# A change to a kernel

A Trainium2 kernel in raw Bass. Each change is traced through the code before it is run; then its result is given, and at the end why.

## The inputs

From the reference program:

~~~python
D_MODEL = 1024
BATCH = 1
SEQ = 256
DEPTH = 2
GRID_W = 64
CTX_LEN = 256
N_MIXERS = 2
N_SUB = 3
D_FF = 2816
MACARON_W = 0.5
NORM_EPS = 1e-6
GDN_DK = 128
GDN_DV = 128
GDN_HEADS = D_MODEL // GDN_DV
GDN_CONV = 5
GDN_CHUNK = 64
GDN_IN = 4 * D_MODEL + 4 * GDN_HEADS
DIFF_HD = 64
DIFF_VD = 2 * DIFF_HD
DIFF_HEADS = D_MODEL // DIFF_VD
DIFF_IN = 3 * D_MODEL
Q_BLOCK = 128
ROPE_BASE = 10000.0
N_GDN = (DEPTH + 1) // 2
N_DIFF = DEPTH // 2
kernel_name = 'hybrid_gdn_diffattn_macaron_dit'
F32 = jnp.float32
_drawn_inputs = setup_inputs
def setup_inputs(seed: int = 0) -> dict:
    key = jax.random.key(seed)
    ks = jax.random.split(key, 24)
    nrm = jax.random.normal
    D = D_MODEL
    dt = jnp.exp(jax.random.uniform(ks[12], (N_GDN, 2, GDN_HEADS), F32, math.log(1e-3), math.log(1e-1)))
    return {
        'x': nrm(ks[0], (BATCH, SEQ, D), F32),
        'c': nrm(ks[1], (BATCH, D), F32),
        'ctx': nrm(ks[2], (BATCH, CTX_LEN, D), F32),
        'c_ctx': nrm(ks[3], (D,), F32),
        'w_mod': nrm(ks[4], (DEPTH, D, N_SUB * 3 * D), F32) * (0.5 * D ** -0.5),
        'b_mod': nrm(ks[5], (DEPTH, N_SUB * 3 * D), F32) * 0.02,
        'norm_pre': 1.0 + 0.02 * nrm(ks[6], (DEPTH, N_SUB, D), F32),
        'norm_post': 1.0 + 0.02 * nrm(ks[7], (DEPTH, N_SUB, D), F32),
        'ffn_w_in': nrm(ks[8], (DEPTH, 2, D, 2 * D_FF), F32) * D ** -0.5,
        'ffn_w_out': nrm(ks[9], (DEPTH, 2, D_FF, D), F32) * D_FF ** -0.5,
        'gdn_w_in': nrm(ks[10], (N_GDN, D, GDN_IN), F32) * D ** -0.5,
        'gdn_conv': nrm(ks[11], (N_GDN, GDN_CONV, 3 * D), F32) * GDN_CONV ** -0.5,
        'gdn_A_log': jnp.log(jax.random.uniform(ks[13], (N_GDN, 2, GDN_HEADS), F32, 1.0, 16.0)),
        'gdn_dt_bias': dt + jnp.log(-jnp.expm1(-dt)),
        'gdn_o_gain': 1.0 + 0.02 * nrm(ks[14], (N_GDN, GDN_DV), F32),
        'gdn_w_out': nrm(ks[15], (N_GDN, D, D), F32) * D ** -0.5,
        'diff_w_in': nrm(ks[16], (N_DIFF, D, DIFF_IN), F32) * D ** -0.5,
        'diff_lambda': nrm(ks[17], (N_DIFF, 4, DIFF_HD), F32) * 0.1,
        'diff_subln': 1.0 + 0.02 * nrm(ks[18], (N_DIFF, DIFF_VD), F32),
        'diff_w_out': nrm(ks[19], (N_DIFF, D, D), F32) * D ** -0.5,
    }
def setup_inputs(seed=0):
    import zlib
    import numpy as np
    out = dict(_drawn_inputs(seed))
    spreads = {}
    factors = {'norm_pre': 4.066,
     'norm_post': 5.508,
     'gdn_o_gain': 8.0,
     'diff_lambda': 5.719,
     'diff_subln': 8.0}
    for name, (base, spread) in spreads.items():
        noise = np.random.default_rng([zlib.crc32(name.encode()), seed]).standard_normal(out[name].shape)
        drawn = base * np.exp(spread * noise) if base else spread * noise
        out[name] = __import__('jax').numpy.asarray(drawn.astype(out[name].dtype))
    for name, factor in factors.items():
        out[name] = (out[name] * factor).astype(out[name].dtype)
    return out
~~~

## The kernel

This version passes the check below. Parts that the changes do not touch are left out, as marked.

~~~python
import math
from contextlib import ExitStack, contextmanager
import numpy as np
import concourse.bass as bass
from concourse import mybir
F32 = mybir.dt.float32
ALU = mybir.AluOpType
ACT = mybir.ActivationFunctionType
AX_X = mybir.AxisListType.X
ds = bass.ds
P = 128
D = 1024
KC = D // P
LAT = 256
CTX = 256
TOK = CTX + LAT
# ... lines 17 to 20 left out
HEADS = 8
# ... lines 22 to 25 left out
NC = TOK // P
# ... lines 27 to 29 left out
LEVELS = [2, 4, 8, 16, 32, 64]
WALK = [[0, 1, 2, 3], [1, 0, 3, 2]]
N_SMALL = 9
SLOTS = 4
UNIT = FC * P
MSLOTS = 4
# ... lines 36 to 42 left out
def constant_blocks():
# ... lines 44 to 48 left out
    pair = (s // 2 == c // 2)
# ... lines 50 to 75 left out
class Steps:
    def __init__(self, eng, sem):
        self.eng, self.sem, self.n, self.i, self.stride = eng, sem, 0, None, 0
    def did(self, ins):
        ins.then_inc(self.sem, 1)
        self.n += 1
        return self.n + self.i * self.stride if self.i is not None else self.n
    def link(self, ins):
        self.eng.wait_ge(self.sem, self.did(ins))
    @contextmanager
    def loop(self, count, stride):
        with self.eng.Fori(0, count) as i:
            before = self.n
            self.i, self.stride = i, stride
            yield i
            assert self.n - before == stride, (self.n - before, stride)
        self.i, self.n = None, before + count * stride
SEMAPHORES = """
# ... lines 94 to 96 left out
 acc_done acc_freed silu_done scales_ready
 out_squared post_sum post_root
 x_squared square_summed pre_root h_ready
 act_steps dve_steps
# ... lines 101 to 107 stand in the diff
 lam_exp
 qk_fixed turned_back rotated scores_done max_done probs_done mixed_done a_turned a_copied
# ... lines 110 to 112 left out
def hybrid_backbone(nc, x, c, ctx_in, c_ctx, w_mod, b_mod, norm_pre, norm_post, ffn_w_in, ffn_w_out,
# ... lines 114 to 129 left out
    with ExitStack() as ctx:
        def sb(name, shape):
            return ctx.enter_context(nc.sbuf_tensor(name, shape, F32))
        S = {name: ctx.enter_context(nc.semaphore(name)) for name in SEMAPHORES}
        w_landed = [ctx.enter_context(nc.semaphore(f"w_landed{i}")) for i in range(SLOTS)]
        m_landed = [ctx.enter_context(nc.semaphore(f"m_landed{i}")) for i in range(MSLOTS)]
        bank = ctx.enter_context(nc.psum_tensor("bank", [P, 8, 512], F32))
# ... lines 137 to 139 left out
        big = sb("big", [P, 4 * KC, TOK])
        ring = sb("ring", [P, SLOTS, UNIT])
        mring = sb("mring", [P, MSLOTS, D])
# ... lines 143 to 150 left out
        pack_w = 5 * 2 * NC
        pack = sb("pack", [P, HEADS, pack_w])
# ... lines 153 to 155 left out
        eps_col = sb("eps_col", [P, 4])
        ROOM = 7464
        room = sb("room", [P, ROOM])
        class Carver:
            def __init__(self, area, size):
                self.area, self.size, self.at = area, size, 0
            def __call__(self, *shape):
                ap = self.area[:, self.at:self.at + int(np.prod(shape))]
                self.at += int(np.prod(shape))
                assert self.at <= self.size, (self.at, self.size)
                if len(shape) == 2:
                    ap = ap.rearrange("p (a b) -> p a b", a=shape[0])
                return ap
        def k_(name):
            at, n = places[name]
            return cst[:, at:at + n]
        ident, ones = k_("ident"), k_("ones")
        flat_big = big[:, :, :].rearrange("p a b -> p (a b)")
        flat_hs = hs[:, :, :].rearrange("p a b -> p (a b)")
        carve = Carver(room, ROOM)
# ... lines 176 to 178 left out
        carve = Carver(room, ROOM)
# ... lines 180 to 182 left out
        ab = carve(TOK)
        gate_t = carve(7, NC * 2 * HEADS)
# ... lines 185 to 209 stand in the diff
        qrot = carve(LAT)
        rtmp = carve(2, LAT)
# ... lines 212 to 217 left out
        rat = carve(LAT)
        lam_prod = amix[:, 0, 0:2 * HALF].rearrange("p (a b) -> p a b", a=2)
# ... lines 220 to 231 stand in the diff
        names = list(ROWS)
        b_mod_col = [prm[:, names.index(f"b_mod{l}"), :] for l in range(DEPTH)]
        norms_col = prm[:, names.index("norms"), :]
        conv_col = prm[:, names.index("conv"), :]
        cond_col = prm[:, names.index("cond"), :]
# ... lines 237 to 304 left out
        def _(pool):
            def mod_loads(l):
                with pool.Fori(0, 9) as v:
                    for k in range(KC):
                        pool.wait_ge(S["mod_started"], l * 9 * KC + v * KC + k + 1)
# ... lines 310 to 328 stand in the diff
                nc.gpsimd.tensor_copy(qraw[:, 0, :], big[:, ds(h, 1), 0:LAT]).then_inc(S["qk_fixed"], 1)
                nc.gpsimd.tensor_copy(qraw[:, 1, :], big[:, ds(h + KC, 1), CTX:TOK]).then_inc(S["qk_fixed"], 1)
                nc.gpsimd.tensor_copy(kall[:, 0:CTX], big[:, ds(h + KC, 1), 0:CTX]).then_inc(S["qk_fixed"], 1)
                nc.gpsimd.tensor_copy(vhead, v_rows[:, :, ds(h * P, P)]).then_inc(S["v_fixed"], 1)
        @block.tensor
        def _(pe):
            mm = nc.tensor.matmul
            turn = nc.tensor.transpose
            pe.wait_ge(S["consts_landed"], 16)
            pe.wait_ge(S["rows_landed"], N_SMALL * 16)
            for b, rows in enumerate(ROWS.values()):
                turn(bank[:, b, 0:rows], rows_in[0:rows, b, :], ident[0:rows, 0:rows]).then_inc(S["rows_turned"], 1)
# ... lines 341 to 382 left out
            for n, (kind, l, j) in enumerate(SUBS):
                u0, g0, c0, p0 = unit0[n], group0[n], lo(n), pre_lo(n)
# ... lines 385 to 390 left out
                if kind == "ffn":
                    def pair(i, a, fresh=False):
# ... lines 393 to 433 left out
                if kind == "gdn":
# ... lines 435 to 444 left out
                    pe.wait_ge(S["acc_freed"], ga + 1 + 4)
# ... lines 446 to 449 left out
                    for d in range(2):
                        mm(bank[:, 5, d * 32:(d + 1) * 32].rearrange("p (n h) -> p n h", n=NC), k_(f"incl{d}"),
# ... lines 452 to 540 stand in the diff
                        unit_wait(uo + r, uo + r)
                        for jj in range(2):
# ... lines 543 to 568 left out
                        def each(sem, per, k):
                            pe.wait_ge(S[sem], h * per + k)
# ... lines 571 to 610 left out
        def _(act):
            fn = nc.scalar.activation
            steps = Steps(act, S["act_steps"])
            def inv_root(dst, src, eps, scale):
                steps.link(fn(dst, src, ACT.Ln, bias=eps, scale=scale))
                return fn(dst, dst, ACT.Exp, scale=-0.5)
# ... lines 617 to 619 left out
            for n, (kind, l, j) in enumerate(SUBS):
                g0, c0, p0 = group0[n], lo(n), pre_lo(n)
# ... lines 622 to 639 left out
                if kind == "gdn":
# ... lines 641 to 651 left out
                    for q in range(KC):
                        g = g0 + 24 + q
                        act.wait_ge(S["acc_done"], g + 1)
                        fn(big[:, 3 * KC + q, :], bank[:, g % 4, :], ACT.Silu).then_inc(S["acc_freed"], 1)
                    g = g0 + 32
                    act.wait_ge(S["acc_done"], g + 1)
                    fn(ab[0:32, :], bank[0:32, g % 4, :], ACT.Copy).then_inc(S["acc_freed"], 1)
# ... lines 659 to 662 left out
                    steps.link(fn(gate_t[:, 1, :], gate_t[:, 1, :], ACT.Exp, scale=-1.0))
                    fn(gate_t[:, 1, :], gate_t[:, 1, :], ACT.Ln, bias=eps_col[:, 2:3])
                    fn(alog[:, :], alog[:, :], ACT.Exp).then_inc(S["a_exp"], 1)
# ... lines 666 to 706 stand in the diff
                        g = g0 + q
                        act.wait_ge(S["acc_done"], g + 1)
                        fn(big[:, q, 0:LAT], bank[:, g % 4, 0:LAT], ACT.Copy).then_inc(S["acc_freed"], 1)
                    for q in range(KC):
                        g = g0 + KC + q
                        act.wait_ge(S["acc_done"], g + 1)
                        fn(big[:, KC + q, :], bank[:, g % 4, :], ACT.Copy).then_inc(S["acc_freed"], 1)
                    for r in range(4):
                        for t in range(NC):
                            g = g0 + 16 + 4 * r + t
                            act.wait_ge(S["acc_done"], g + 1)
                            fn(v_rows[:, t, r * 256:(r + 1) * 256], bank[:, g % 4, 0:256], ACT.Copy).then_inc(S["acc_freed"], 1)
# ... lines 719 to 721 left out
                        def each(sem, per, k):
                            act.wait_ge(S[sem], h * per + k)
# ... lines 724 to 753 left out
        def _(dve):
# ... lines 755 to 782 left out
            for n, (kind, l, j) in enumerate(SUBS):
                g0, c0, p0 = group0[n], lo(n), pre_lo(n)
# ... lines 785 to 815 left out
                if kind == "gdn":
                    v_.memset(convp, 0.0).then_inc(S["pads_zeroed"], 1)
                    with steps.loop(3, KC * (TAPS - 1)) as i:
                        for q in range(KC):
                            dve.wait_ge(S["acc_freed"], g0 + 4 + i * KC + q + 1)
                            o = convs[:, q % 2, :].rearrange("p (s t) -> p s t", s=2)
                            def tap(t, i=i, q=q):
                                return conv_col[:, ds(i * KC + (t * 3 * KC + q), 1)]
                            steps.link(v_.tensor_scalar(o, conv_in[:, q % 2, :, 0:LAT], tap(0), None, ALU.mult))
                            for t in range(1, TAPS):
                                last = v_.scalar_tensor_tensor(o, conv_in[:, q % 2, :, t:t + LAT], tap(t), o, ALU.mult, ALU.add)
# ... lines 827 to 832 stand in the diff
                        return a.unsqueeze(1).to_broadcast([P, NC, 2 * HEADS])
                    dve.wait_ge(S["ab_turned"], 1)
                    dve.wait_ge(S["lam_landed"], 48)
                    steps.link(v_.tensor_tensor(by_token(0), bank[:, 4, 0:P].rearrange("p (n h) -> p n h", n=NC)[:, :, 0:16],
# ... lines 837 to 847 left out
                    v_.tensor_tensor(gate_t[:, 5, :], bank[:, 6, 0:64], gate_t[:, 6, :], ALU.subtract).then_inc(S["G_exp"], 1)
                    dve.wait_ge(S["b_sigmoid"], 1)
                    dve.wait_ge(S["G_exp"], 2)
                    for f, src in enumerate((2, 6, 3, 4, 5)):
                        for d in range(2):
# ... lines 853 to 943 stand in the diff
                    steps.link(v_.tensor_tensor(lam_prod[:, :, :], lp[:, :, 0, :], lp[:, :, 1, :], ALU.mult))
                    v_.tensor_reduce(lamv[:, 0:2], lam_prod[:, :, :], axis=AX_X, op=ALU.add).then_inc(S["lam_exp"], 1)
# ... lines 946 to 948 left out
                    v_.tensor_scalar(lamv[:, 6:7], cond_col[:, 17:18], 1.0 - LAM_INIT, None, ALU.mult
                                     ).then_inc(S["head_closed"], 1)
                    with steps.loop(HEADS, 2 + 4 + 2 * 3) as h:
                        def each(sem, per, k):
                            dve.wait_ge(S[sem], h * per + k)
# ... lines 954 to 1027 left out
~~~

## The check

Each version is built for the chip and then run in the instruction-level simulator with its race detector on. The run must end, and the outputs must be finite and agree with the reference within bounds. A version can fail by a data race, a semaphore race, a deadlock, NaN or inf, wrong values, a read of memory that it has not written, or a refusal by the build. The simulator fills memory that was never written with NaN and refuses most reads of bytes that still belong to an earlier tile.

## Change 1, to the kernel above

~~~diff
--- before.py
+++ after.py
@@ -101,7 +101,7 @@
  conv_done
  ab_turned b_sigmoid a_abs a_exp g_ready G_summed G_exp head_closed
  qk_squared v_fixed pack_fixed qk_sums qk_roots qk_normed kv_turned grams decays_spread
- kv_copied exps_done tail_done qdec_done kdec_done diffs_done decays_done masked_done m2_done
+ kv_copied exps_done tail_done qdec_done kdec_done diffs_done decays_done incl_done intra_done o_normed m2_done
  t_turned t_copied p1_done p1_masked ty_done ty_updated
  ks_done r_done v_done v_scaled o_done o_added s_done s_updated
  o_squared o_sum o_root
@@ -185,25 +185,30 @@
         carve = Carver(room, ROOM)
         qk_n = carve(2, TOK)
         vfix = carve(TOK)
-        vtok = carve(TOK)
         ktok = carve(TOK)
         ktail = carve(2, TOK)
         kdec = carve(2, TOK)
         qdec = carve(2, TOK)
-        intra = carve(2, TOK)
         state = carve(2, P)
         r0 = carve(2, P)
         vnew = carve(2, P)
-        hpack = carve(pack_w)
         osum = vfix
-        orin = ktok
+        vtok = [carve(TOK), ring[:, 0, KC * 256:KC * 256 + TOK]]
+        hpack = [carve(pack_w), ring[:, 1, KC * 256:KC * 256 + pack_w]]
+        orin = ring[:, 2, KC * 256:KC * 256 + TOK]
         carve = Carver(flat_hs, KC * TOK)
         expg = carve(2, TOK)
         m2t = carve(2, TOK)
         yy = carve(2, TOK)
         p1m = carve(2, TOK)
-        tt_ = expg
-        gt = yy
+        carve = Carver(mring[:, :, :].rearrange("p a b -> p (a b)"), MSLOTS * D)
+        sqk = carve(2, TOK)
+        tt_ = carve(2, TOK)
+        gt = carve(2, TOK)
+        intra_odd = carve(2, TOK)
+        carve = Carver(room, ROOM)
+        carve(7464 - 1024)
+        intra = [carve(2, TOK), intra_odd]
         carve = Carver(room, ROOM)
         qraw = carve(2, LAT)
         kall = carve(TOK)
@@ -220,12 +225,18 @@
         carve = Carver(flat_hs, KC * TOK)
         probs = carve(4, TOK)
         v_rows = flat_big[:, 2 * KC * TOK:3 * KC * TOK].rearrange("p (t d) -> p t d", t=NC)
+        def heads_of(loop, body):
+            with loop(HEADS // 2 - 1) as it:
+                for par in range(2):
+                    body(it * 2 + par, par, True)
+            body(HEADS - 2, 0, True)
+            body(HEADS - 1, 1, False)
         def chunks(a):
             return a.rearrange("p (n e) -> p n e", n=NC)
-        def per_token(f, d):
-            return hpack[:, (f * 2 + d) * NC:(f * 2 + d + 1) * NC].unsqueeze(2).to_broadcast([P, NC, P])
-        def col(f, d, t):
-            return hpack[:, (f * 2 + d) * NC + t:(f * 2 + d) * NC + t + 1]
+        def per_token(f, d, par):
+            return hpack[par][:, (f * 2 + d) * NC:(f * 2 + d + 1) * NC].unsqueeze(2).to_broadcast([P, NC, P])
+        def col(f, d, t, par):
+            return hpack[par][:, (f * 2 + d) * NC + t:(f * 2 + d) * NC + t + 1]
         rows_in = flat_big[:, 0:len(ROWS) * P].rearrange("p (a b) -> p a b", a=len(ROWS))
         x_in = flat_big[:, 1024:1024 + NC * D].rearrange("p (t d) -> p t d", t=NC)
         y_out = flat_big[:, 0:2 * D].rearrange("p (t d) -> p t d", t=2)
@@ -310,19 +321,45 @@
                         pool.dma_start(mring[:, k % MSLOTS, :], w_mod[l, k * P:(k + 1) * P, ds(v * D, D)]
                                        ).then_inc(m_landed[k % MSLOTS], 16)
             mod_loads(0)
-            with pool.Fori(0, HEADS) as h:
-                pool.wait_ge(S["head_closed"], h + 1)
-                nc.gpsimd.tensor_copy(vfix, big[:, ds(h + 2 * KC, 1), :]).then_inc(S["v_fixed"], 1)
-                nc.gpsimd.tensor_copy(hpack, pack[:, ds(h, 1), :]).then_inc(S["pack_fixed"], 1)
-                pool.wait_ge(S["pack_fixed"], h + 1)
-                pool.wait_ge(S["kv_copied"], h * 2 + 1)
+            def of(sem, n, per, k):
+                pool.wait_ge(S[sem], n * per + k)
+            def v_fix(n):
+                nc.gpsimd.tensor_copy(vfix, big[:, ds(n + 2 * KC, 1), :]).then_inc(S["v_fixed"], 1)
+            def incl_decays(n, par):
                 for d in range(2):
-                    nc.gpsimd.tensor_tensor(chunks(ktail[:, d, :]), chunks(ktok), per_token(4, d),
+                    of("decays_done", n, 2, d + 1)
+                    nc.gpsimd.tensor_tensor(chunks(intra[par][:, d, :]), chunks(gt[:, d, :]),
+                                            k_(f"incl{d}").unsqueeze(1).to_broadcast([P, NC, P]), ALU.mult
+                                            ).then_inc(S["incl_done"], 1)
+            def decayed_qk(n):
+                of("t_turned", n, 2, 2)
+                of("exps_done", n, 2, 2)
+                for d in range(2):
+                    nc.gpsimd.tensor_tensor(qdec[:, d, :], qk_n[:, 1, :], expg[:, d, :], ALU.mult).then_inc(S["qdec_done"], 1)
+                for d in range(2):
+                    nc.gpsimd.tensor_tensor(kdec[:, d, :], qk_n[:, 0, :], expg[:, d, :], ALU.mult).then_inc(S["kdec_done"], 1)
+            def one_head(h, par, more):
+                of("kv_copied", h, 2, 2)
+                of("pack_fixed", h, 1, 1)
+                for d in range(2):
+                    nc.gpsimd.tensor_tensor(chunks(ktail[:, d, :]), chunks(ktok), per_token(4, d, par),
                                             ALU.mult).then_inc(S["tail_done"], 1)
-                for d in range(2):
-                    pool.wait_ge(S["exps_done"], h * 2 + d + 1)
-                    nc.gpsimd.tensor_tensor(qdec[:, d, :], qk_n[:, 1, :], expg[:, d, :],
-                                            ALU.mult).then_inc(S["qdec_done"], 1)
+                if more:
+                    of("head_closed", h, 1, 1)
+                    v_fix(h + 1)
+                    incl_decays(h + 1, 1 - par)
+                    decayed_qk(h + 1)
+                of("o_root", h, 1, 1)
+                nc.gpsimd.tensor_tensor(osum, osum, orin, ALU.mult).then_inc(S["o_normed"], 1)
+                of("o_normed", h, 1, 1)
+                nc.gpsimd.tensor_tensor(big[:, ds(h + 2 * KC, 1), :], osum.unsqueeze(1), big[:, ds(h + 3 * KC, 1), :], ALU.mult
+                                        ).then_inc(S["head_closed"], 1)
+            pool.wait_ge(S["head_closed"], 1)
+            v_fix(0)
+            incl_decays(0, 0)
+            decayed_qk(0)
+            heads_of(lambda n: pool.Fori(0, n), one_head)
+            pool.wait_ge(S["head_closed"], HEADS + 1)
             mod_loads(1)
             with pool.Fori(0, HEADS) as h:
                 pool.wait_ge(S["head_closed"], h + (HEADS + 2))
@@ -452,89 +489,114 @@
                            gate_t[:, 2, :].rearrange("p (n h) -> p n h", n=NC)[:, :, d * HEADS:(d + 1) * HEADS],
                            start=True, stop=True)
                     mm(bank[:, 6, 0:64], ones, gate_t[:, 2, :], start=True, stop=True).then_inc(S["G_summed"], 1)
-                    with pe.Fori(0, HEADS) as h:
-                        def each(sem, per, k):
-                            pe.wait_ge(S[sem], h * per + k)
-                        each("head_closed", 1, 1)
-                        each("qk_squared", 2, 2)
-                        mm(bank[:, 0, :], ones, p1m[:, 0, :], start=True, stop=True)
-                        mm(bank[:, 1, :], ones, p1m[:, 1, :], start=True, stop=True).then_inc(S["qk_sums"], 1)
-                        each("pack_fixed", 1, 1)
+                    def of(sem, n, per, k):
+                        pe.wait_ge(S[sem], n * per + k)
+                    n_lev = len(LEVELS)
+                    ch = [slice(t * P, (t + 1) * P) for t in range(NC)]
+                    def qk_square_sums(n):
+                        of("qk_squared", n, 2, 2)
+                        for a in range(2):
+                            last = mm(bank[:, 6 + a, :], ones, sqk[:, a, :], start=True, stop=True)
+                        last.then_inc(S["qk_sums"], 1)
+                    def spread_decays(n, par):
+                        of("qk_roots", n, 2, 2)
+                        of("pack_fixed", n, 1, 1)
                         for d in range(2):
                             for t in range(NC):
-                                last = mm(bank[:, 6 + d, t * P:(t + 1) * P],
-                                          hpack[:, d * NC + t:d * NC + t + 1].to_broadcast([P, P]), k_(f"incl{d}"),
-                                          start=True, stop=True)
+                                last = mm(bank[:, 6 + d, ch[t]], hpack[par][:, d * NC + t:d * NC + t + 1].to_broadcast([P, P]),
+                                          k_(f"incl{d}"), start=True, stop=True)
                             last.then_inc(S["decays_spread"], 1)
-                        each("v_fixed", 1, 1)
+                    def turn_kv(n):
+                        of("diffs_done", n, 2, 2)
+                        of("exps_done", n, 2, 2)
+                        of("v_fixed", n, 1, 1)
                         for t in range(NC):
-                            turn(bank[:, 3, t * P:(t + 1) * P], vfix[:, t * P:(t + 1) * P], ident)
-                        each("qk_normed", 2, 2)
+                            turn(bank[:, 6, ch[t]], vfix[:, ch[t]], ident)
+                        of("qk_normed", n, 2, 2)
                         for t in range(NC):
-                            last = turn(bank[:, 2, t * P:(t + 1) * P], qk_n[:, 0, t * P:(t + 1) * P], ident)
+                            last = turn(bank[:, 7, ch[t]], qk_n[:, 0, ch[t]], ident)
                         last.then_inc(S["kv_turned"], 1)
+                    def grams(n):
+                        of("kv_copied", n, 2, 2)
                         for t in range(NC):
-                            last = mm(bank[:, 4 + t // 2, (t % 2) * 256:(t % 2) * 256 + 256].rearrange("p (a b) -> p a b", a=2),
-                                      qk_n[:, 0, t * P:(t + 1) * P], qk_n[:, :, t * P:(t + 1) * P], start=True, stop=True)
+                            last = mm(bank[:, 6 + t // 2, (t % 2) * 256:(t % 2) * 256 + 256].rearrange("p (a b) -> p a b", a=2),
+                                      qk_n[:, 0, ch[t]], qk_n[:, :, ch[t]], start=True, stop=True)
                         last.then_inc(S["grams"], 1)
-                        for d in range(2):
-                            each("m2_done", 2, d + 1)
-                            if d == 0:
-                                each("kv_copied", 2, 2)
+                    def first_t(n):
+                        for d in range(2):
+                            of("m2_done", n, 2, d + 1)
                             for t in range(NC):
-                                last = turn(bank[:, 2 + d, t * P:(t + 1) * P], yy[:, d, t * P:(t + 1) * P], ident)
+                                last = turn(bank[:, 4 + d, ch[t]], gt[:, d, ch[t]], ident)
                             last.then_inc(S["t_turned"], 1)
+                    def one_head(h, par, more):
                         for q, w in enumerate(LEVELS):
+                            y = yy if q else gt
                             for d in range(2):
                                 if q == 0:
-                                    each("t_copied", 2, d + 1)
+                                    of("t_copied", h, 2, d + 1)
                                 else:
-                                    each("ty_updated", 2 * len(LEVELS), 2 * (q - 1) + d + 1)
+                                    of("ty_updated", h, 2 * n_lev, 2 * (q - 1) + d + 1)
                                 for t in range(NC):
-                                    tc = slice(t * P, (t + 1) * P)
-                                    last = mm(bank[:, d, tc], m2t[:, d, tc], tt_[:, d, tc], start=True, stop=True)
+                                    last = mm(bank[:, d, ch[t]], m2t[:, d, ch[t]], tt_[:, d, ch[t]], start=True, stop=True)
                                 last.then_inc(S["p1_done"], 1)
+                            if more and q == 0:
+                                of("intra_done", h, 2, 2)
+                                qk_square_sums(h + 1)
+                            if more and q == 1:
+                                spread_decays(h + 1, 1 - par)
+                            if more and q == 4:
+                                turn_kv(h + 1)
                             for d in range(2):
-                                each("p1_masked", 2 * len(LEVELS), 2 * q + d + 1)
+                                of("p1_masked", h, 2 * n_lev, 2 * q + d + 1)
+                                if w != LEVELS[-1]:
+                                    for t in range(NC):
+                                        mm(bank[:, 2 + d, ch[t]], y[:, d, ch[t]], p1m[:, d, ch[t]], start=True, stop=True)
                                 for t in range(NC):
-                                    tc = slice(t * P, (t + 1) * P)
-                                    if w != LEVELS[-1]:
-                                        mm(bank[:, 2 + d, tc], yy[:, d, tc], p1m[:, d, tc], start=True, stop=True)
-                                for t in range(NC):
-                                    tc = slice(t * P, (t + 1) * P)
-                                    last = mm(bank[:, 4 + d, tc], p1m[:, d, tc], yy[:, d, tc], start=True, stop=True)
+                                    last = mm(bank[:, 4 + d, ch[t]], p1m[:, d, ch[t]], y[:, d, ch[t]], start=True, stop=True)
                                 last.then_inc(S["ty_done"], 1)
-                        each("kdec_done", 2, 2)
-                        each("qdec_done", 2, 2)
-                        each("tail_done", 2, 2)
+                        of("kdec_done", h, 2, 2)
+                        of("qdec_done", h, 2, 2)
+                        of("tail_done", h, 2, 2)
                         for st in range(NC):
+                            tc = [ch[WALK[d][st]] for d in range(2)]
                             for d in range(2):
-                                tc = slice(WALK[d][st] * P, (WALK[d][st] + 1) * P)
                                 if st:
-                                    each("s_updated", 6, 2 * (st - 1) + d + 1)
-                                    mm(bank[:, d, 0:P], kdec[:, d, tc], state[:, d, :], start=True, stop=True
+                                    of("s_updated", h, 6, 2 * (st - 1) + d + 1)
+                                    mm(bank[:, d, 0:P], kdec[:, d, tc[d]], state[:, d, :], start=True, stop=True
                                        ).then_inc(S["ks_done"], 1)
                             for d in range(2):
-                                tc = slice(WALK[d][st] * P, (WALK[d][st] + 1) * P)
                                 if st:
-                                    each("r_done", 6, 2 * (st - 1) + d + 1)
+                                    of("r_done", h, 6, 2 * (st - 1) + d + 1)
                                 else:
-                                    each("ty_updated", 2 * len(LEVELS), 2 * (len(LEVELS) - 1) + d + 1)
-                                mm(bank[:, 2 + d, 0:P], yy[:, d, tc], r0[:, d, :] if st else vtok[:, tc],
+                                    of("ty_updated", h, 2 * n_lev, 2 * (n_lev - 1) + d + 1)
+                                mm(bank[:, d, P:2 * P], yy[:, d, tc[d]], r0[:, d, :] if st else vtok[par][:, tc[d]],
                                    start=True, stop=True).then_inc(S["v_done"], 1)
+                            if more and st == 0:
+                                grams(h + 1)
                             for d in range(2):
-                                tc = slice(WALK[d][st] * P, (WALK[d][st] + 1) * P)
                                 if st:
-                                    each("o_added", 8, 2 * (st - 1) + d + 1)
-                                    mm(bank[:, 4 + d, 0:P], state[:, d, :], qdec[:, d, tc], start=True, stop=False)
-                                each("v_scaled", 8, 2 * st + d + 1)
+                                    of("o_added", h, 8, 2 * (st - 1) + d + 1)
+                                    mm(bank[:, 2 + d, 0:P], state[:, d, :], qdec[:, d, tc[d]], start=True, stop=False)
+                                of("v_scaled", h, 8, 2 * st + d + 1)
                                 if st < NC - 1:
-                                    mm(bank[:, 6 + d, 0:P], ktail[:, d, tc], vnew[:, d, :], start=True, stop=True
+                                    mm(bank[:, d, 2 * P:3 * P], ktail[:, d, tc[d]], vnew[:, d, :], start=True, stop=True
                                        ).then_inc(S["s_done"], 1)
-                                mm(bank[:, 4 + d, 0:P], vnew[:, d, :], intra[:, d, tc], start=(st == 0), stop=True
+                                if st == 0:
+                                    of("intra_done", h, 2, 2)
+                                mm(bank[:, 2 + d, 0:P], vnew[:, d, :], intra[par][:, d, tc[d]], start=(st == 0), stop=True
                                    ).then_inc(S["o_done"], 1)
-                        each("o_squared", 1, 1)
-                        mm(bank[:, 0, :], ones, orin, start=True, stop=True).then_inc(S["o_sum"], 1)
+                        if more:
+                            first_t(h + 1)
+                            of("intra_done", h + 1, 2, 2)
+                        of("o_squared", h, 1, 1)
+                        mm(bank[:, 6, :], ones, orin, start=True, stop=True).then_inc(S["o_sum"], 1)
+                    pe.wait_ge(S["head_closed"], 1)
+                    qk_square_sums(0)
+                    spread_decays(0, 0)
+                    turn_kv(0)
+                    grams(0)
+                    first_t(0)
+                    heads_of(lambda n: pe.Fori(0, n), one_head)
                     pe.wait_ge(S["head_closed"], HEADS + 1)
                     uo, go = u0 + 17, g0 + 33
                     for r in range(4):
@@ -666,41 +728,64 @@
                     act.wait_ge(S["G_exp"], 1)
                     fn(gate_t[:, 4, :], bank[:, 6, 0:64], ACT.Exp)
                     fn(gate_t[:, 5, :], gate_t[:, 5, :], ACT.Exp).then_inc(S["G_exp"], 1)
-                    with steps.loop(HEADS, 3) as h:
-                        def each(sem, per, k):
-                            act.wait_ge(S[sem], h * per + k)
-                        each("head_closed", 1, 1)
-                        fn(p1m[:, 0, :], big[:, ds(h, 1), :], ACT.Square).then_inc(S["qk_squared"], 1)
-                        fn(p1m[:, 1, :], big[:, ds(h + KC, 1), :], ACT.Square).then_inc(S["qk_squared"], 1)
-                        each("qk_sums", 1, 1)
-                        inv_root(intra[:, 0, :], bank[:, 0, :], eps_col[:, 1:2], float(P)).then_inc(S["qk_roots"], 1)
-                        inv_root(intra[:, 1, :], bank[:, 1, :], eps_col[:, 0:1], 1.0).then_inc(S["qk_roots"], 1)
-                        for d in range(2):
-                            each("decays_spread", 2, d + 1)
+                    def of(sem, n, per, k):
+                        act.wait_ge(S[sem], n * per + k)
+                    def qk_squares(n):
+                        for a in range(2):
+                            fn(sqk[:, a, :].unsqueeze(1), big[:, ds(n + a * KC, 1), :], ACT.Square).then_inc(S["qk_squared"], 1)
+                    def qk_roots(n):
+                        of("qk_sums", n, 1, 1)
+                        inv_root(sqk[:, 0, :], bank[:, 6, :], eps_col[:, 1:2], float(P)).then_inc(S["qk_roots"], 1)
+                        inv_root(sqk[:, 1, :], bank[:, 7, :], eps_col[:, 0:1], 1.0).then_inc(S["qk_roots"], 1)
+                    def exps(n):
+                        for d in range(2):
+                            of("decays_spread", n, 2, d + 1)
                             fn(expg[:, d, :], bank[:, 6 + d, :], ACT.Exp).then_inc(S["exps_done"], 1)
-                        each("kv_turned", 1, 1)
-                        fn(ktok, bank[:, 2, :], ACT.Copy).then_inc(S["kv_copied"], 1)
-                        fn(vtok, bank[:, 3, :], ACT.Copy).then_inc(S["kv_copied"], 1)
-                        for d in range(2):
-                            each("diffs_done", 2, d + 1)
+                    def decays(n, par):
+                        for d in range(2):
+                            of("diffs_done", n, 2, d + 1)
                             fn(gt[:, d, :], gt[:, d, :], ACT.Exp).then_inc(S["decays_done"], 1)
-                        for d in range(2):
-                            each("t_turned", 2, d + 1)
-                            if d == 0:
-                                each("kdec_done", 2, 2)
-                                each("qdec_done", 2, 2)
-                            fn(tt_[:, d, :], bank[:, 2 + d, :], ACT.Copy).then_inc(S["t_copied"], 1)
+                        of("kv_turned", n, 1, 1)
+                        fn(vtok[par], bank[:, 6, :], ACT.Copy).then_inc(S["kv_copied"], 1)
+                        fn(ktok, bank[:, 7, :], ACT.Copy).then_inc(S["kv_copied"], 1)
+                    def first_t(n):
+                        for d in range(2):
+                            of("t_turned", n, 2, d + 1)
+                            fn(tt_[:, d, :], bank[:, 4 + d, :], ACT.Copy).then_inc(S["t_copied"], 1)
+                    def one_head(h, par, more):
+                        if more:
+                            of("m2_done", h, 2, 2)
+                            qk_squares(h + 1)
+                            qk_roots(h + 1)
+                            of("kdec_done", h, 2, 2)
+                            of("tail_done", h, 2, 2)
+                            exps(h + 1)
+                            decays(h + 1, 1 - par)
                         for st in range(NC):
                             for d in range(2):
-                                t = WALK[d][st]
-                                each("v_done", 8, 2 * st + d + 1)
+                                of("v_done", h, 8, 2 * st + d + 1)
                                 if st:
-                                    each("o_done", 8, 2 * (st - 1) + d + 1)
-                                fn(vnew[:, d, :], bank[:, 2 + d, 0:P], ACT.Copy, scale=col(2, d, t)).then_inc(S["v_scaled"], 1)
-                        each("o_added", 8, 8)
+                                    of("o_done", h, 8, 2 * (st - 1) + d + 1)
+                                fn(vnew[:, d, :], bank[:, d, P:2 * P], ACT.Copy, scale=col(2, d, WALK[d][st], par)
+                                   ).then_inc(S["v_scaled"], 1)
+                        of("o_added", h, 8, 8)
+                        of("head_closed", h, 1, 1)
                         fn(orin, osum, ACT.Square).then_inc(S["o_squared"], 1)
-                        each("o_sum", 1, 1)
-                        inv_root(orin, bank[:, 0, :], eps_col[:, 0:1], 1.0 / P).then_inc(S["o_root"], 1)
+                        if more:
+                            first_t(h + 1)
+                        of("o_sum", h, 1, 1)
+                        inv_root(orin, bank[:, 6, :], eps_col[:, 0:1], 1.0 / P).then_inc(S["o_root"], 1)
+                    act.wait_ge(S["head_closed"], 1)
+                    qk_squares(0)
+                    qk_roots(0)
+                    exps(0)
+                    decays(0, 0)
+                    first_t(0)
+                    @contextmanager
+                    def pairs(n):
+                        with steps.loop(n, 2 * 3) as it:
+                            yield it
+                    heads_of(pairs, one_head)
                     go = g0 + 33
                 if kind == "diff":
                     for q in range(KC):
@@ -827,6 +912,9 @@
                                 if t < TAPS - 1:
                                     steps.link(last)
                             last.then_inc(S["conv_done"], 1)
+                    for q in range(KC):
+                        dve.wait_ge(S["acc_freed"], g0 + 24 + q + 1 + 4)
+                        v_.tensor_scalar(big[:, 3 * KC + q, :], big[:, 3 * KC + q, :], cond_col[:, 16:17], None, ALU.mult)
                     def by_token(a):
                         return gate_t[:, a, :].rearrange("p (n h) -> p n h", n=NC)
                     def over_tokens(a):
@@ -853,91 +941,134 @@
                             last = v_.tensor_copy(pack[:, :, (f * 2 + d) * NC:(f * 2 + d + 1) * NC],
                                                   gate_t[:, src, :].rearrange("p (n d h) -> p d h n", n=NC, d=2)[:, d])
                     last.then_inc(S["head_closed"], 1)
-                    with steps.loop(HEADS, 13) as h:
-                        def each(sem, per, k):
-                            dve.wait_ge(S[sem], h * per + k)
-                        def over_chunks(name):
-                            return k_(name).unsqueeze(1).to_broadcast([P, NC, P])
-                        each("qk_roots", 2, 2)
-                        v_.tensor_tensor(qk_n[:, 1, :].unsqueeze(1), big[:, ds(h, 1), :], intra[:, 0, :].unsqueeze(1), ALU.mult
+                    def of(sem, n, per, k):
+                        dve.wait_ge(S[sem], n * per + k)
+                    def over_chunks(name):
+                        return k_(name).unsqueeze(1).to_broadcast([P, NC, P])
+                    gram = bank[:, 6:8, :].rearrange("p b f -> p (b f)").rearrange("p (t a c) -> p t a c", t=NC, a=2)
+                    n_lev = len(LEVELS)
+                    taken = {}
+                    def fix_pack(n, par):
+                        v_.tensor_copy(hpack[par].unsqueeze(1), pack[:, ds(n, 1), :]).then_inc(S["pack_fixed"], 1)
+                    def norm_qk(n):
+                        of("qk_roots", n, 2, 2)
+                        v_.tensor_tensor(qk_n[:, 1, :].unsqueeze(1), big[:, ds(n, 1), :], sqk[:, 0, :].unsqueeze(1), ALU.mult
                                          ).then_inc(S["qk_normed"], 1)
-                        v_.tensor_tensor(qk_n[:, 0, :].unsqueeze(1), big[:, ds(h + KC, 1), :], intra[:, 1, :].unsqueeze(1), ALU.mult
+                        v_.tensor_tensor(qk_n[:, 0, :].unsqueeze(1), big[:, ds(n + KC, 1), :], sqk[:, 1, :].unsqueeze(1), ALU.mult
                                          ).then_inc(S["qk_normed"], 1)
-                        for d in range(2):
-                            each("exps_done", 2, d + 1)
-                            last = steps.did(v_.tensor_tensor(chunks(gt[:, d, :]), chunks(bank[:, 6 + d, :]),
-                                                              per_token(1, d), ALU.subtract))
-                        dve.wait_ge(steps.sem, last)
-                        for d in range(2):
+                    def subtract_g(n, par):
+                        of("pack_fixed", n, 1, 1)
+                        for d in range(2):
+                            of("exps_done", n, 2, d + 1)
+                            taken["g", d] = steps.did(v_.tensor_tensor(chunks(gt[:, d, :]), chunks(bank[:, 6 + d, :]),
+                                                                       per_token(1, d, par), ALU.subtract))
+                    def bound_g():
+                        for d in range(2):
+                            dve.wait_ge(steps.sem, taken["g", d])
                             v_.tensor_scalar(gt[:, d, :], gt[:, d, :], 0.0, None, ALU.min).then_inc(S["diffs_done"], 1)
-                        each("qk_normed", 2, 2)
-                        for d in range(2):
-                            v_.tensor_tensor(kdec[:, d, :], qk_n[:, 0, :], expg[:, d, :], ALU.mult).then_inc(S["kdec_done"], 1)
-                        for d in range(2):
-                            each("decays_done", 2, d + 1)
-                            steps.did(v_.tensor_tensor(chunks(p1m[:, d, :]), chunks(gt[:, d, :]), over_chunks(f"strict{d}"), ALU.mult))
-                            last = steps.did(v_.tensor_tensor(chunks(intra[:, d, :]), chunks(gt[:, d, :]), over_chunks(f"incl{d}"), ALU.mult))
-                        dve.wait_ge(steps.sem, last)
-                        for d in range(2):
-                            last = steps.did(v_.tensor_tensor(chunks(p1m[:, d, :]), chunks(p1m[:, d, :]), per_token(2, d), ALU.mult))
-                        each("grams", 1, 1)
-                        gram = bank[:, 4:6, :].rearrange("p b f -> p (b f)").rearrange("p (t a c) -> p t a c", t=NC, a=2)
-                        for d in range(2):
-                            v_.tensor_tensor(chunks(intra[:, d, :]), gram[:, :, 1, :], chunks(intra[:, d, :]), ALU.mult)
-                        dve.wait_ge(steps.sem, last)
-                        for d in range(2):
-                            last = steps.did(v_.tensor_tensor(chunks(m2t[:, d, :]), gram[:, :, 0, :], chunks(p1m[:, d, :]), ALU.mult))
-                        dve.wait_ge(steps.sem, last)
-                        for d in range(2):
-                            last = steps.did(v_.tensor_tensor(chunks(yy[:, d, :]), chunks(m2t[:, d, :]), over_chunks(f"pair{d}"), ALU.mult))
-                        dve.wait_ge(steps.sem, last)
-                        for d in range(2):
-                            v_.tensor_tensor(chunks(yy[:, d, :]), chunks(yy[:, d, :]), over_chunks("ident"), ALU.add
+                    def strict_decays(n):
+                        of("qk_normed", n, 2, 2)
+                        for d in range(2):
+                            of("decays_done", n, 2, d + 1)
+                            taken["strict", d] = steps.did(v_.tensor_tensor(chunks(sqk[:, d, :]), chunks(gt[:, d, :]),
+                                                                            over_chunks(f"strict{d}"), ALU.mult))
+                    def times_beta(par):
+                        for d in range(2):
+                            dve.wait_ge(steps.sem, taken["strict", d])
+                            taken["beta", d] = steps.did(v_.tensor_tensor(chunks(sqk[:, d, :]), chunks(sqk[:, d, :]),
+                                                                          per_token(2, d, par), ALU.mult))
+                    def make_m2(n):
+                        of("grams", n, 1, 1)
+                        for d in range(2):
+                            dve.wait_ge(steps.sem, taken["beta", d])
+                            taken["m2", d] = steps.did(v_.tensor_tensor(chunks(m2t[:, d, :]), gram[:, :, 0, :], chunks(sqk[:, d, :]), ALU.mult))
+                    def pair_m2(n):
+                        of("incl_done", n, 2, 2)
+                        for d in range(2):
+                            dve.wait_ge(steps.sem, taken["m2", d])
+                            taken["pair", d] = steps.did(v_.tensor_tensor(chunks(gt[:, d, :]), chunks(m2t[:, d, :]),
+                                                                          over_chunks(f"pair{d}"), ALU.mult))
+                    def first_y():
+                        for d in range(2):
+                            dve.wait_ge(steps.sem, taken["pair", d])
+                            v_.tensor_tensor(chunks(gt[:, d, :]), chunks(gt[:, d, :]), over_chunks("ident"), ALU.add
                                              ).then_inc(S["m2_done"], 1)
-                        n_lev = len(LEVELS)
+                    def make_intra(par):
+                        for d in range(2):
+                            v_.tensor_tensor(chunks(intra[par][:, d, :]), gram[:, :, 1, :], chunks(intra[par][:, d, :]), ALU.mult
+                                             ).then_inc(S["intra_done"], 1)
+                    def one_head(h, par, more):
+                        if more:
+                            fix_pack(h + 1, 1 - par)
                         for q, w in enumerate(LEVELS):
                             for d in range(2):
-                                each("p1_done", 2 * n_lev, 2 * q + d + 1)
+                                of("p1_done", h, 2 * n_lev, 2 * q + d + 1)
                                 v_.tensor_tensor(chunks(p1m[:, d, :]), chunks(bank[:, d, :]), over_chunks(f"lev{d}_{w}"),
                                                  ALU.mult).then_inc(S["p1_masked"], 1)
+                            if more and q == 1:
+                                of("kdec_done", h, 2, 2)
+                                norm_qk(h + 1)
+                            if more and q == 2:
+                                subtract_g(h + 1, 1 - par)
+                            if more and q == 3:
+                                bound_g()
+                            if more and q == 4:
+                                strict_decays(h + 1)
+                            if more and q == 5:
+                                times_beta(1 - par)
                             for d in range(2):
-                                each("ty_done", 2 * n_lev, 2 * q + d + 1)
+                                of("ty_done", h, 2 * n_lev, 2 * q + d + 1)
                                 if w != LEVELS[-1]:
                                     v_.tensor_tensor(tt_[:, d, :], tt_[:, d, :], bank[:, 2 + d, :], ALU.subtract)
-                                v_.tensor_tensor(yy[:, d, :], yy[:, d, :], bank[:, 4 + d, :], ALU.subtract
+                                v_.tensor_tensor(yy[:, d, :], (yy if q else gt)[:, d, :], bank[:, 4 + d, :], ALU.subtract
                                                  ).then_inc(S["ty_updated"], 1)
+                        of("head_closed", h, 1, 1)
                         for st in range(NC):
                             for d in range(2):
                                 if st:
                                     t = WALK[d][st]
-                                    each("ks_done", 6, 2 * (st - 1) + d + 1)
-                                    v_.tensor_tensor(r0[:, d, :], vtok[:, t * P:(t + 1) * P], bank[:, d, 0:P], ALU.subtract
+                                    of("ks_done", h, 6, 2 * (st - 1) + d + 1)
+                                    v_.tensor_tensor(r0[:, d, :], vtok[par][:, t * P:(t + 1) * P], bank[:, d, 0:P], ALU.subtract
                                                      ).then_inc(S["r_done"], 1)
                             if st < NC - 1:
                                 for d in range(2):
-                                    each("s_done", 6, 2 * st + d + 1)
+                                    of("s_done", h, 6, 2 * st + d + 1)
                                     if st == 0:
-                                        last = v_.tensor_copy(state[:, d, :], bank[:, 6 + d, 0:P])
+                                        last = v_.tensor_copy(state[:, d, :], bank[:, d, 2 * P:3 * P])
                                     else:
-                                        each("s_updated", 6, 2 * (st - 1) + d + 1)
-                                        last = v_.scalar_tensor_tensor(state[:, d, :], state[:, d, :], col(3, d, WALK[d][st]),
-                                                                       bank[:, 6 + d, 0:P], ALU.mult, ALU.add)
+                                        of("s_updated", h, 6, 2 * (st - 1) + d + 1)
+                                        last = v_.scalar_tensor_tensor(state[:, d, :], state[:, d, :], col(3, d, WALK[d][st], par),
+                                                                       bank[:, d, 2 * P:3 * P], ALU.mult, ALU.add)
                                     last.then_inc(S["s_updated"], 1)
+                            if more:
+                                [lambda: make_m2(h + 1), lambda: pair_m2(h + 1), first_y, lambda: make_intra(1 - par)][st]()
                             if st % 2:
-                                each("o_added", 8, 2 * st)
+                                of("o_added", h, 8, 2 * st)
                             for d in range(2):
                                 t = WALK[d][st]
-                                each("o_done", 8, 2 * st + d + 1)
+                                of("o_done", h, 8, 2 * st + d + 1)
                                 o = osum[:, t * P:(t + 1) * P]
                                 if st % 2:
-                                    last = v_.tensor_tensor(o, o, bank[:, 4 + d, 0:P], ALU.add)
+                                    last = v_.tensor_tensor(o, o, bank[:, 2 + d, 0:P], ALU.add)
                                 else:
-                                    last = v_.tensor_copy(o, bank[:, 4 + d, 0:P])
+                                    last = v_.tensor_copy(o, bank[:, 2 + d, 0:P])
                                 last.then_inc(S["o_added"], 1)
-                        each("o_root", 1, 1)
-                        steps.link(v_.tensor_tensor(osum, osum, orin, ALU.mult))
-                        v_.scalar_tensor_tensor(big[:, ds(h + 2 * KC, 1), :], osum.unsqueeze(1), cond_col[:, 16:17],
-                                                big[:, ds(h + 3 * KC, 1), :], ALU.mult, ALU.mult).then_inc(S["head_closed"], 1)
+                    dve.wait_ge(S["head_closed"], 1)
+                    fix_pack(0, 0)
+                    norm_qk(0)
+                    subtract_g(0, 0)
+                    bound_g()
+                    strict_decays(0)
+                    times_beta(0)
+                    make_m2(0)
+                    pair_m2(0)
+                    first_y()
+                    make_intra(0)
+                    @contextmanager
+                    def pairs(n):
+                        with steps.loop(n, 2 * 10) as it:
+                            yield it
+                    heads_of(pairs, one_head)
                     go = g0 + 33
                 if kind == "diff":
                     lp = lam_row[:, :].rearrange("p (a b c) -> p a b c", a=2, b=2)
~~~

### Trace

1. Hunks in order.
- Semaphores: masked_done out; incl_done, intra_done, o_normed in.
- Buffers: vtok, hpack and intra are doubled. The odd halves sit in `ring` slots 0 and 1 and in `mring`. orin moves to ring slot 2; sqk, tt_ and gt go to `mring`.
- Helpers: `heads_of` runs three loop trips of two heads, then heads 6 and 7. per_token and col take par.
- Pool: now does v_fix, incl_decays, qdec, kdec, ktail and the closing products.
- PE: prepares head h+1 inside head h using banks 6 and 7. The walk uses banks 0 and 1 in three column ranges, and banks 2 and 3 for o.
- ACT: the same split, stride 2*3.
- DVE: pre-multiplies the gates by cond_col 16, prepares h+1 between levels, stride 2*10.

2. Do the spaces fit? Room: qk_n 1024, vfix 512, ktok 512, ktail/kdec/qdec 3072 make 5120. State/r0/vnew 768 gives 5888, vtok[0] 512 gives 6400, hpack[0] 5·2·4=40 gives 6440. intra[0] begins at 7464-1024 = 6440 and ends at 7464: no overlap. flat_hs: 4·1024 = 4096 = KC*TOK. mring: 4·1024 = 4096 = MSLOTS*D. The ring slices end at 2048+512 = 2560. D_FF=2816 gives FC=22 and UNIT=2816. All fit.

3. Can a weight DMA hit the ring slices? The GDN input is 4096+32 columns, so 17 units, matching `uo = u0 + 17`. Its output takes four 256-column units, one per slot, 2048 columns each by that arithmetic. The loading lines are left out. A later FFN unit needs a slot that PE frees only after `pe.wait_ge(S["head_closed"], HEADS + 1)`. Nothing printed puts a DMA over columns 2048 to 2560 during the heads.

4. mring: `pool.wait_ge(S["head_closed"], HEADS + 1)` precedes mod_loads(1). head_closed counts DVE's 1 plus eight from Pool, so 9 means head 7 is closed, and every read of tt_, gt, sqk and intra_odd lies before it.

5. Gate scaling: DVE waits acc_freed ≥ g0+24+q+5. The convolution uses g+1+4 for group g, the same form. ACT's Silu of group g0+24+q depends on nothing DVE does later. Pool reads the gates after head_closed, which DVE increments afterwards. The product has the same factors as before.

6. Prologue, head 0. ACT squares (qk_squared 2), PE sums (qk_sums 1), ACT roots (qk_roots 2), DVE norms (qk_normed 2). PE spreads after qk_roots 2 and pack_fixed 1. ACT exps give exps_done 2; DVE subtracts and bounds (diffs_done 2). PE turns after diffs_done, exps_done, v_fixed 1 and qk_normed. ACT copies (kv_copied 2), PE makes grams. Pool incl_done 2 needs decays_done 2; pair_m2 waits for it before overwriting gt. m2_done 2, t_turned 2, intra_done 2 follow. No wait points forward.

7. Middle head h=3 (it=1, par=1, next par 0), for a cycle. DVE q1 waits kdec_done ≥ 8, which Pool gave in head 2, and qk_roots(4), which ACT gives after PE's sums at q0. DVE q2 waits exps_done(4); PE spread at q1 before its ty work. ACT exps wait tail_done(3), Pool's first work in the head. PE turn_kv at q4 needs diffs_done from DVE q3. DVE q4 needs decays_done, which ACT does before waiting kv_turned. In the walk, PE issues both v products before grams(4); ACT copied K and V before waiting v_done. DVE at st 0 waits s_done, then grams. At st 1 it needs incl_done(4), which Pool supplies before blocking on t_turned(4). PE reaches first_t(4) after the walk, with m2_done from DVE st 2, then intra_done from st 3. ACT's Square precedes its first_t, and PE's turns precede its o_squared wait. No cycle.

8. Do v_fix(h+1) and osum, the same bytes, collide? v_fix(h+1) follows Pool's closing of h-1 and kv_copied(h), so the old V has been turned. DVE writes osum only after o_done(h). PE issues that after turn_kv(h+1) at q4, and matmuls complete in program order as the Trainium skill's TensorE page states. `of("head_closed", h, 1, 1)` on DVE and ACT protects the previous osum and orin reads. Pool's self-read is covered by `of("o_normed", h, 1, 1)`.

9. Are banks 0 and 1 shared at one time in the walk? The Trainium skill's PSUM page makes any two engines on one bank and quadrant a collision, even in disjoint columns. For d: ks waits s_updated; v waits r_done; s waits v_scaled; the next ks waits s_updated. At st 0, v follows p1_masked. So PE, DVE and ACT alternate. o in bank 2+d waits o_added, and at st 0 the last use of that bank was level 4, already updated. Its two products form one group: start=True, then start=False.

10. Banks 6 and 7: sums(h+1) wait intra_done(h) and qk_squared(h+1), and ACT issues those squares after its read in o_root(h-1). The two ACT operations there are linked and the read has finished. Spread waits qk_roots; turns wait diffs_done and exps_done; grams wait kv_copied; the o sum waits intra_done(h+1). Banks 4 and 5: first_t follows the last ty_updated, and PE's q0 write follows t_copied through p1_masked.

11. Overwrites of carried data.
- expg: ACT waits kdec_done and tail_done but not qdec_done(h). Each Pool core runs its share of qdec before kdec, so a completed kdec covers the qdec reads in those partitions.
- qk_n: kdec_done(h) likewise, with PE's grams(h) long done.
- ktok: tail_done(h). qdec and kdec: t_turned(h+1), issued after the whole walk of h.
- ktail: Pool reaches it only after o_root of the previous head.
- hpack[1-par]: its last readers of h-1 finished before o_done, since PE waited tail_done and v_scaled.
- sqk: ACT waits m2_done(h) after make_m2 read it. gt: after q0 both PE and DVE are done with it; subtract_g comes at q2.
- intra[1-par]: written after o_root(h-1), so PE's reads are over.
- m2t: make_m2(h+1) follows s_done, after p1 of level 5.

12. Step counts: a DVE head with more makes 2+2+2+2+2 = 10 `did` calls, so 20 per trip. ACT makes 2+1 = 3, so 6. Each `taken` value is used in the same head. After the loop n = before + 3·stride and head 6 counts plainly; head 7 needs none on DVE and one on ACT.

13. Last head: no preparation. Bank 6 was last read by ACT's o_root(6), which precedes Square(7). PE's final wait is 9, and the differential layer's first threshold HEADS+2 = 10 is met by DVE's later increment.

14. Operands: Pool touches only SBUF, broadcast shapes agree ([P,1,512] and [P,4,128]), and DVE takes at most one PSUM input per operation.

15. No fault was found. The riskiest access is v_fix(h+1) into the bytes of osum, closed by the head_closed waits together with turn_kv before the walk. Left-out lines for ring and mring loads keep some risk. The forecast is a pass.

Verdict before the run: it passes the check (chance of passing: 84 in 100).

### Result

The version passed the check.

## Why change 1 passed

A near version failed with a data race:

~~~text
PsumBankConflict: PSUM bank conflict (core 0): PE WRITE(bank) and the earlier DVE READ(bank) both use PSUM bank 6, partitions 0-31, and nothing orders them: the earlier instruction is DVE instruction #317 and engine PE is only synchronized with DVE instructions through #315.
Prior Instruction I-7025 : DVE TensorTensor out=[dt.float32@room_set+6952:[[7464, 128], [1, 512]]] in=[dt.float32@bank_set+3200:[[4096, 128], [256, 4], [1, 128]], dt.float32@room_set+6952:[[7464, 128], [1, 512]]] op=AluOpType.mult  update:S[intra_done]++1
[cut]
~~~

From that version to this one:

~~~diff
--- before.py
+++ after.py
@@ -541,4 +541,5 @@
                                 last.then_inc(S["p1_done"], 1)
                             if more and q == 0:
+                                of("intra_done", h, 2, 2)
                                 qk_square_sums(h + 1)
                             if more and q == 1:
~~~

PSUM bank 6 at head 0 is the tightest place. `make_intra(0)` reads `gram` in banks 6 and 7, and `qk_square_sums(1)` then writes both.

Without the added wait, the sums wait only for `qk_squared`. ACT issues those squares after `of("m2_done", h, 2, 2)`. DVE increments `m2_done` in `first_y`, before `make_intra`.

The near version's message fits this. It names a DVE product updating `intra_done`, reading bank elements from 3200 (6·512+128) and writing `room` at 6952 (6440+512). That is the second half of `intra[0]`. PE was synchronized only through #315, likely the second `m2_done` instruction; #317 is the second `intra_done` one.

`of("intra_done", h, 2, 2)` before `qk_square_sums(h + 1)` makes PE wait for 2 at h=0. For later heads, `of("intra_done", h + 1, 2, 2)` at the end of the previous head already required the same value, so among the sums the new line decides only head 0. The other wait in head 0, at `st == 0`, comes after the sums.

The deciding rule is in the message and the Trainium skill's PSUM page: two engines may not access one bank and quadrant at once, so their accesses need an order. The same hazard stands on the chip; no chip run is shown.

The trace in hindsight. The forecast was right. Step 10 decided it with "sums(h+1) wait intra_done(h)", though it did not notice that this line is essential only at head 0, where no earlier head's end has waited. The recounted figures hold: 7464 columns in `room`, 10 DVE and 3 ACT counts per head with `more`, and a final `head_closed` of 9. Step 3 rested on left-out load lines; the result settles that doubt about the `ring` slices in the simulator. Steps 4 and 11 left unexamined the first writes into `mring` after `mod_loads(0)` and the reuse of `vtok`; the pass shows no fault there in the simulator.

To carry over. When a software-pipelined loop reuses PSUM banks, check the first trip separately: a wait at the end of the previous trip does not protect it, so the prologue's last reader must be waited for before the first reuse.
